# A change to a kernel

A Trainium2 kernel in Tile. Each change is traced through the code before it is run; then its result is given, and at the end why.

## The inputs

From the reference program:

~~~python
D_MODEL = 1024
BATCH = 1
SEQ = 1024
DEPTH = 1
HEAD_DIM = 64
A_Q_HEADS = 8
A_KV_HEADS = 2
A_WIDTH = A_Q_HEADS * HEAD_DIM
A_KV_WIDTH = A_KV_HEADS * HEAD_DIM
WINDOW = 128
BLOCK = 128
B_WIDTH = 256
B_BLOCKS = 4
B_BLOCK_DIM = B_WIDTH // B_BLOCKS
CONV_WIDTH = 4
LRU_C = 8.0
C_HEADS = 4
C_WIDTH = C_HEADS * HEAD_DIM
DECAY_RANK = 32
AICL_RANK = 32
VRES_RANK = 16
C_SHIFT_WIDTH = 3 * C_WIDTH + DECAY_RANK + AICL_RANK
GN_EPS = 64e-5
D_MIX = A_WIDTH + B_WIDTH + C_WIDTH
SPLIT_SIZES = (A_WIDTH, A_KV_WIDTH, A_KV_WIDTH, A_WIDTH,
               B_WIDTH, B_WIDTH,
               C_SHIFT_WIDTH, C_WIDTH)
D_IN = sum(SPLIT_SIZES)
LN_EPS = 1e-5
ALPHA = (2 * DEPTH) ** 0.25
BETA = (8 * DEPTH) ** -0.25
_first_inputs = first_inputs
_narrow_inputs = first_inputs
DEPTH_2 = 2
N_A = DEPTH_2 // 2
N_B = DEPTH_2 - N_A
N_META = 16
POOL_WINDOWS = (2, 4, 8, 16)
N_POOL_GROUPS = len(POOL_WINDOWS)
POOL_GROUP_DIM = D_MODEL // N_POOL_GROUPS
N_HEADS = 8
QK_NOPE_DIM = 128
def setup_inputs(seed=0):
    out = dict(first_inputs(seed))
    for name, value in second_inputs(seed + 1).items():
        if name != "x":
            out[name + "_2"] = value
    return out
def setup_inputs(seed=0):
    import zlib
    import numpy as np
    out = dict(_drawn_inputs(seed))
    spreads = {}
    factors = {'attn_sinks': 3.326,
     'meta_tokens_2': 3.48,
     'a_norm_2': 3.158,
     'a_scale_2': 3.119,
     'b_norm_2': 8.0,
     'b_q_norm_2': 8.0,
     'kv_norm_2': 8.0,
     'kv_lat_norm_2': 8.0,
     'router_g_bias_2': 22.047,
     'router_e_bias_2': 6.861}
    for name, (base, spread) in spreads.items():
        noise = np.random.default_rng([zlib.crc32(name.encode()), seed]).standard_normal(out[name].shape)
        drawn = base * np.exp(spread * noise) if base else spread * noise
        out[name] = __import__('jax').numpy.asarray(drawn.astype(out[name].dtype))
    for name, factor in factors.items():
        out[name] = (out[name] * factor).astype(out[name].dtype)
    return out
~~~

## The kernel

This version passes the check below. Parts that the changes do not touch are left out, as marked.

~~~python
import itertools
import numpy as np
from contextlib import ExitStack
import concourse.bacc as bacc
import concourse.bass as bass
import concourse.tile as tile
from concourse import mybir
from concourse._compat import with_exitstack
from concourse.bass_utils import run_bass_kernel_spmd
F32 = mybir.dt.float32
F32R = mybir.dt.float32r
BF16 = mybir.dt.bfloat16
# ... lines 13 to 16 left out
PSUM = bass.MemoryType.PSUM
DRAM = bass.MemoryType.DRAM
D = 1024
S = 1024
NMETA = 16
L = S + NMETA
NT = 9
# ... lines 24 to 78 left out
def setup(K, ctx, cst):
    nc, tc = K.nc, K.tc
    K.const = ctx.enter_context(tc.tile_pool(name="const", bufs=1))
    K.small = K.moec = K.work = K.wring = None
    K.dram = ctx.enter_context(tc.tile_pool(name="dram", bufs=1, space=DRAM))
    K.ident = K.const.tile([128, 128], F32, name="ident")
    nc.scalar.dma_start(K.ident, cst["ident"])
    vec = K.const.tile([128, sum(n for _, n in VECTORS)], F32, name="vec")
    nc.scalar.dma_start(vec, K.A["vec"])
    K.vec = {}
    o = 0
    for name, n in VECTORS:
        K.vec[name] = vec[:, o:o + n]
# ... lines 92 to 94 left out
    nc.scalar.dma_start(base, cst["base"])
# ... lines 96 to 99 left out
    K.upper_b = K.const.tile([128, 128], BF16, name="upper_b")
    nc.vector.tensor_copy(K.upper_b, K.upper)
    K.ones_b = K.const.tile([128, 128], BF16, name="ones_b")
    nc.vector.memset(K.ones_b, 1.0)
    K.mhalf = K.const.tile([128, 1], F32, name="mhalf")
    nc.vector.memset(K.mhalf, -0.5)
    K.rank8 = K.const.tile([128, 8], F32, name="rank8")
    nc.vector.tensor_scalar(K.rank8, K.iota[:, 0:8], -1.0, 8.0, op0=ALU.mult, op1=ALU.add)
    K.rank4 = K.rank8[:, 4:8]
    K.hn_d = [K.dram.tile([moe_rows(l)[0], D], F32, name=f"hn_d{l}") for l in range(2)]
    K.y_d = [K.dram.tile([2 * moe_rows(l)[0], D], F32, name=f"y_d{l}") for l in range(2)]
CH = 32
NCH = S // CH
# ... lines 113 to 119 stand in the diff
    c = {}
    c["bones"] = (p[:, None] // 64 == p[None, :] // 64).astype(f)
    sm = np.ones((128, 256), f)
    sm[:, ::CH] = 0
    c["scanm"] = sm
    h, s = (p % 64) // 32, p % 32
    t = np.arange(32)
    m = np.zeros((128, 2, 2, 32), f)
    for a in range(2):
        for g in range(2):
            ok = (s[:, None] < t[None, :]) if a == 0 else (s[:, None] <= t[None, :])
            m[:, a, g, :] = (h[:, None] == g) & ok
    c["maskg"] = m.reshape(128, 128)
# ... lines 133 to 141 stand in the diff
    nc.tensor.matmul(out, lhsT=l[0], rhs=r[1], start=False, stop=False)
    nc.tensor.matmul(out, lhsT=l[1], rhs=r[0], start=False, stop=stop)
def split(nc, src, hi, lo, scale=None):
    if scale is None:
        nc.scalar.activation(hi, src, AF.Copy)
    else:
        nc.scalar.activation(hi, src, AF.Copy, scale=scale)
    if scale is None:
# ... lines 150 to 156 stand in the diff
    def add(w, prio, gen, wait=0.0):
        w.n += 1
        w.streams.append([prio, w.n, w.t + wait, gen])
        w.streams.sort(key=lambda x: x[:2])
    def run(w, until):
        while not until():
            late = []
            for s in list(w.streams):
                if s[2] > w.t + 1e-6:
                    late.append(s[2])
# ... lines 167 to 172 left out
                if r is not None:
# ... lines 174 to 179 left out
class First:
    def __init__(f, K, cst):
        f.K = K
# ... lines 183 to 185 left out
        f.cst = {}
        n = sum(w for _, w in FIRST_CONST)
        t = c.tile([128, n], F32, name="cfirst")
        nc.scalar.dma_start(t, cst["first"])
        o = 0
        for name, w in FIRST_CONST:
            f.cst[name] = t[:, o:o + w]
            o += w
        v = f.v = K.vec
        hb = c.tile([128, 6, 2], F32, name="vhb")
# ... lines 196 to 209 left out
        f.d_in = d.tile([5, 256, S], F32, name="d_in")
        f.d_op = d.tile([5, 256, S], F32, name="d_op")
        f.d_n = d.tile([4, NCH, 32, 32], F32, name="d_n")
        f.d_z = d.tile([4, NCH, 32, 32], F32, name="d_z")
    def load_x(f):
        nc, K = f.nc, f.K
        f.xT = (f.arena[:, 0:8192].rearrange("p (j t) -> p j t", j=8).bitcast(F32R),
                f.arena[:, 8192:16384].rearrange("p (j t) -> p j t", j=8).bitcast(F32R))
        f.have_x = 0
        for i in range(8):
            x = f.io.tile([128, D], F32, name="x_in", tag="x_in", bufs=4)
            nc.sync.dma_start(x, f.A["x"][0, i * 128:(i + 1) * 128, :])
            for a in range(2):
                tp = f.ps.tile([128, 4, 128], F32, name="tpx", tag=("tpp", "rg")[a])
                for j in range(4):
                    nc.tensor.transpose(tp[:, j, :], x[:, (4 * a + j) * 128:(4 * a + j + 1) * 128], K.ident)
                ix = (slice(None), slice(4 * a, 4 * a + 4), slice(i * 128, (i + 1) * 128))
                split(nc, tp, f.xT[0][ix], f.xT[1][ix])
                if a:
                    f.have_x = i + 1
                yield 0.43, 0.3
    def wload(f, cols):
        nc = f.nc
        raw = f.wp.tile([128, 8, 128], F32, name="wraw", tag="wraw", bufs=1)
        m = 0
        for c0, n in cols:
            nc.sync.dma_start(raw[:, :, m:m + n], f.A["w_in"][0][:, c0:c0 + n].rearrange("(j p) c -> p j c", p=128))
            m += n
        hi = f.wp.tile([128, 8, 128], F32R, name="whi", tag="whi", bufs=2)
        lo = f.wp.tile([128, 8, 128], F32R, name="wlo", tag="wlo", bufs=2)
        nc.scalar.activation(hi[:, :, :m], raw[:, :, :m], AF.Copy)
        f.lo_eng.tensor_tensor(lo[:, :, :m], raw[:, :, :m], hi[:, :, :m].bitcast(F32), op=ALU.subtract)
        return hi, lo, m
    def mtiles(f, items):
        nc = f.nc
        nxt = f.wload(items[0][0])
        for k, (cols, make, ready) in enumerate(items):
            while ready is not None and not ready():
                yield None
            sink = make()
            hi, lo, m = nxt
            if k + 1 < len(items):
                nxt = f.wload(items[k + 1][0])
            for h in range(2):
                while f.have_x < 4 * h + 4:
                    yield None
                ps = f.ps.tile([128, 512], F32, name="pm", tag="acc", bufs=2)
                t = slice(h * 512, (h + 1) * 512)
                for j in range(8):
                    mm3(nc, ps[:m], (hi[:, j, :m], lo[:, j, :m]), (f.xT[0][:, j, t], f.xT[1][:, j, t]),
                        start=j == 0, stop=j == 7)
                    if j == 7:
                        sink(h, ps[:m])
                    yield 0.65, 0.0
    def shifted(f, B, mucol, m, then):
        nc, v = f.nc, f.v
        cs = B.tile([128, S + 1], F32, name="cs", tag="cs", bufs=1)
        nc.gpsimd.memset(cs[:, 0:1], 0.0)
        def sink(h, ps):
            nc.scalar.activation(cs[:m, 1 + h * 512:513 + h * 512], ps, AF.Copy)
            if h:
                d = B.tile([128, S], F32, name="csd", tag="csd", bufs=1)
                nc.gpsimd.tensor_tensor(d[:m], cs[:m, 0:S], cs[:m, 1:S + 1], op=ALU.subtract)
                xs = B.tile([128, S], F32, name="xs", tag="xs", bufs=2)
                nc.vector.scalar_tensor_tensor(xs[:m], d[:m], v["mu"][:m, mucol:mucol + 1], cs[:m, 1:S + 1], op0=ALU.mult,
                                               op1=ALU.add)
                then(xs)
        return sink
    def c_items(f, B):
        nc = f.nc
        def low(wl):
            nc.scalar.activation(wl[0:32], wl[0:32], AF.Tanh)
            x3 = [B.tile([96, S], F32R, name=f"x3{i}", bufs=1) for i in range(2)]
            for i, x in enumerate(x3):
                r, o = slice(32 * i, 32 * i + 32), slice(32 - 32 * i, 64 - 32 * i)
                nc.scalar.activation(x[r], wl[r], AF.Copy)
                nc.vector.tensor_tensor(x[o], wl[r], x[r].bitcast(F32), op=ALU.subtract)
                nc.gpsimd.tensor_copy(x[64:96], wl[r])
            f.W.add(1, f.low_rank(B, x3), 12.0)
        items = [([(C_C + 768, 64)], lambda: f.shifted(B, 6, 64, low), None)]
        for n, c0, m0 in ((2, 256, 2), (3, 0, 0), (4, 512, 4)):
            for q in range(2):
                def put(xs, n=n, q=q):
                    nc.scalar.dma_start(f.d_in[n, q * 128:(q + 1) * 128, :], xs)
                items.append(([(C_C + c0 + q * 128, 128)], lambda q=q, m0=m0, put=put: f.shifted(B, m0 + q, 128, put), None))
        return items
    def low_rank(f, B, x3):
        nc, v = f.nc, f.v
        w3 = B.tile([96, 2, 256], F32R, name="w3", bufs=1)
        raw = B.tile([96, 2, 256], F32, name="w2", bufs=1)
# ... lines 300 to 318 left out
    def prep(f, P, u):
        nc, K, v = f.nc, f.K, f.v
        ts = slice(u * 256, (u + 1) * 256)
        W = [128, 2, 256]
        T = lambda n, b=1: P.tile(W, F32, name="p_" + n, tag="p_" + n, bufs=b)
# ... lines 324 to 336 left out
        sq = P.tile(W, F32, name="p_sq", tag="p_w", bufs=3)
        nc.scalar.activation(sq, kk, AF.Square)
        yield 0.0, 6.0
        ps = f.ps.tile([128, 512], F32, name="pk", tag="rs")
        nc.tensor.matmul(ps, lhsT=f.cst["bones"], rhs=fl(sq), start=True, stop=True)
        nc.scalar.activation(fl(sq), ps, AF.Sqrt, bias=f.e12)
        nc.vector.reciprocal(sq, sq)
        tt(kk, kk, sq, op=ALU.mult)
# ... lines 345 to 351 left out
        ps = f.ps.tile([128, 512], F32, name="pb", tag="rs")
        nc.tensor.matmul(ps, lhsT=f.cst["bones"], rhs=fl(t), start=True, stop=True)
        bon = T("bon")
        stt(fl(bon), ps, 0.5, fl(vv), op0=ALU.mult, op1=ALU.mult)
# ... lines 356 to 358 left out
            nc.vector.tensor_tensor_scan(Ls[:, q, :], f.cst["scanm"], sg[:, q, :], 0.0, ALU.mult, ALU.add)
        e = P.tile(W, F32, name="p_e", tag="p_w", bufs=3)
        gt(sg, Ls, sg, op=ALU.subtract)
        nc.scalar.activation(e, sg, AF.Exp, scale=-HC)
# ... lines 363 to 365 left out
        nc.scalar.activation(e2, Ls, AF.Exp, scale=-HC)
# ... lines 367 to 370 left out
        nc.scalar.activation(e3, Ls, AF.Exp, scale=HC)
# ... lines 372 to 375 left out
        yield 0.86, 7.0
        pn = f.ps.tile([128, 8, 32], F32, name="pn", tag="rc")
        for c in range(8):
            t = slice(c * CH, (c + 1) * CH)
            for q in range(2):
                for h in range(2):
                    rows = slice(h * 64, h * 64 + 64)
                    o = 32 * (2 * q + h)
                    nc.tensor.matmul(pn[o:o + 32, c, :], lhsT=a[rows, q, t], rhs=kk[rows, q, t], start=True, stop=True)
        n1 = P.tile([128, 8, 32], F32, name="n1", tag="n1", bufs=1)
        nc.scalar.activation(n1, pn, AF.Copy)
# ... lines 387 to 389 left out
        yield 1.0, 0.0
    def solve(f, P):
# ... lines 392 to 398 left out
        for i in range(31):
            sh = [128, i + 1, 31 - i]
            t = tmp[:, :i + 1, i + 1:]
            nc.vector.tensor_tensor(t, x[:, :i + 1, i:i + 1].to_broadcast(sh), n[:, None, i, i + 1:].to_broadcast(sh), op=ALU.mult)
            nc.vector.tensor_tensor(x[:, :i + 1, i + 1:], x[:, :i + 1, i + 1:], t, op=ALU.add)
        nc.gpsimd.dma_start(f.d_z.rearrange("g c j t -> (g c) j t"), x)
    def chain_init(f, R):
        nc = f.nc
        f.bk = []
# ... lines 408 to 423 stand in the diff
        ars = R.tile([128, 2, 2, 128], F32, name="ars", tag="ars", bufs=2)
        bon = R.tile([128, 2, 128], F32, name="bon", tag="bon", bufs=2)
        for i in range(2):
            nc.sync.dma_start(c2[:, i], sh(i))
            nc.sync.dma_start(ars[:, :, i], sh(2 + i))
        nc.sync.dma_start(bon, sh(4))
        cv = R.tile([128, 2, 128], F32, name="cv", tag="cv", bufs=1)
        nc.sync.dma_start(cv, f.d_in[4, :, ts].rearrange("(q p) t -> p q t", p=128))
        for q4 in range(4):
            nc.sync.dma_start(zb[32 * q4:32 * q4 + 32, :, q4, :], f.d_z[q4, g * 4:(g + 1) * 4].rearrange("c j t -> j c t"))
        cp = lambda o, i: nc.scalar.activation(o, i, AF.Copy)
        for h in range(2):
            rows = slice(64 * h, 64 * h + 64)
            pq = lambda t: t[rows].rearrange("p q (c t) -> p c q t", c=4)
# ... lines 438 to 448 stand in the diff
        yield 0.0, 5.0
# ... lines 450 to 466 stand in the diff
        def local_b(i):
            g, c = divmod(i, 4)
            bk, ars = f.bk[g % 2][0], loads[g][0]
            cs = slice(c * CH, (c + 1) * CH)
            st = f.ps.tile([128, 512], F32, name="rg", tag="rg")
            gps = st[:, 0:128].rearrange("p (q x t) -> p q x t", q=2, x=2)
            for q in range(2):
                nc.tensor.matmul(gps[:, q], lhsT=bk[:, c, 2 * q:2 * q + 2].rearrange("p x h t -> p (x h t)"),
                                 rhs=ars[:, q, :, cs], start=True, stop=True)
            ge = R.tile([128, 2, 2, 2, 32], F32, name="ge", tag="ge", bufs=2)
            for q in range(2):
                nc.vector.tensor_tensor(ge[:, q], gps[:, q][:, :, None, :].to_broadcast([128, 2, 2, 32]), mask, op=ALU.mult)
            return ge
        X, bkt = local_a(0)
        yield 0.5, 0.0
        ge = local_b(0)
        yield 0.22, 1.0
# ... lines 484 to 490 stand in the diff
            S0 = f.S
            SP = R.tile([128, 2, 64], F32, name="SP", tag="SP", bufs=2)
            nc.gpsimd.tensor_tensor(SP, S0, f.pc[:, :, i][:, :, None].to_broadcast([128, 2, 64]), op=ALU.mult)
            e = f.ps.tile([128, 512], F32, name="re", tag="rg")[:, 0:64]
            for q in range(2):
                o = slice(64 * q, 64 * q + 64)
                kr = slice(64, 128) if q == 0 else slice(0, 64)
                nc.tensor.matmul(e[o], lhsT=fh(ar[:, c, q, 0]), rhs=S0[:, q, :], start=True, stop=False)
                nc.tensor.matmul(e[o], lhsT=fh(ge[kr, q, 0]), rhs=X[kr, q, :], start=False, stop=True)
            es = R.tile([128, 64], F32, name="es", tag="es", bufs=2)
            nc.vector.tensor_copy(es, e)
            yield 0.3, 0.0
            more = i + 1 < NCH
            if more:
                local = local_a(i + 1)
                yield 0.5, f.gap[2]
            else:
                yield 0.0, 0.6
            d = f.ps.tile([128, 512], F32, name="rd", tag="rc")[:, 0:64]
            nc.tensor.matmul(d, lhsT=zb[:, c].rearrange("p q t -> p (q t)"), rhs=es, start=True, stop=True)
            nc.vector.tensor_copy(X[0:64, 0, :], d[0:64])
            nc.scalar.activation(X[64:128, 1, :], d[64:128], AF.Copy)
            yield 0.1, 0.0
            if more:
                ge1 = local_b(i + 1)
                yield 0.22, f.gap[0]
            else:
                yield 0.0, 0.7
            s = f.ps.tile([128, 512], F32, name="rx", tag="rs")[:, 0:128].rearrange("p (q v) -> p q v", q=2)
            for q in range(2):
                nc.tensor.matmul(s[:, q, :], lhsT=bkt[:, q, :], rhs=X[:, q, :], start=True, stop=True)
            f.S = R.tile([128, 2, 64], F32, name="S1", tag="S", bufs=3)
            for q in range(2):
                nc.vector.scalar_tensor_tensor(f.S[:, q, :], s[:, q, :], f.pc[:, q, i:i + 1], SP[:, q, :],
                                               op0=ALU.mult, op1=ALU.add)
            yield 0.2, 0.0
            yp = f.ps.tile([128, 512], F32, name="ry", tag="rc")[:, 0:64]
            for q in range(2):
                o = slice(64 * q, 64 * q + 64)
                nc.tensor.matmul(yp[o], lhsT=fh(ar[:, c, q, 1]), rhs=S0[:, q, :], start=True, stop=False)
                nc.tensor.matmul(yp[o], lhsT=fh(ge[:, q, 1]), rhs=X[:, q, :], start=False, stop=True)
            nc.scalar.activation(yall[:, c, :], yp, AF.Copy)
            if c == 3:
                f.W.add(1, f.chain_out(R, g, loads.pop(g)))
            yield 0.3, f.gap[1]
            if more:
# ... lines 537 to 550 stand in the diff
        nc.vector.tensor_scalar(var, var, 1.0 / 64, 64e-5, op0=ALU.mult, op1=ALU.add)
# ... lines 552 to 570 stand in the diff
        def sink(h, ps):
            t = f.wp.tile([128, 512], F32, name="st", tag="st", bufs=1)
            nc.scalar.activation(t, ps, AF.Tanh, scale=0.5)
            nc.vector.scalar_tensor_tensor(f.y[:, m, h * 512:(h + 1) * 512], t, 1.0, ps, op0=ALU.add, op1=ALU.mult)
        return cols, lambda: sink, None
    def lru_item(f, P, q):
        nc = f.nc
        def make():
            xb = P.tile([128, S + 3], F32, name="xb", tag="xb", bufs=1)
            nc.gpsimd.memset(xb[:, 0:3], 0.0)
            def sink(h, ps):
                nc.scalar.activation(xb[:, 3 + h * 512:515 + h * 512], ps, AF.Copy)
                if h:
                    f.xb.append(xb)
            return sink
        return [(C_XB + q * 128, 128)], make, lambda: f.conv == 2 * q
    def lru(f, P):
        nc, K, v = f.nc, f.K, f.v
        stt = nc.vector.scalar_tensor_tensor
        gw = P.tile([128, 2, 2, 128], F32, name="gw", bufs=1)
        nc.scalar.dma_start(gw, f.A["gw"])
        for q in range(2):
            while len(f.xb) <= q:
                yield None
            xb = f.xb[q]
            prev = 0.0
            for h in range(2):
                t0 = h * 512
                T = lambda n, b=1: P.tile([128, 512], F32, name="u_" + n, tag="u_" + n, bufs=b)
                xc = T("xc", 2)
                nc.scalar.activation(xc, xb[:, t0 + 3:t0 + 515], AF.Identity, scale=v["conv_w"][:, q, 3:4],
                                     bias=v["conv_b"][:, q:q + 1])
                for w in (2, 1, 0):
                    stt(xc, xb[:, t0 + w:t0 + w + 512], v["conv_w"][:, q, w:w + 1], xc, op0=ALU.mult, op1=ALU.add)
                f.conv += 1
                yield 0.0, 5.0
                th = []
                for g in range(2):
                    ps = f.ps.tile([128, 512], F32, name="pg", tag=("sc", "oo")[g])
                    nc.tensor.matmul(ps, lhsT=gw[:, g, q, :], rhs=xc, start=True, stop=True)
                    t = T(f"th{g}")
                    nc.scalar.activation(t, ps, AF.Tanh, scale=0.5, bias=v["hb"][:, 2 + g, q:q + 1])
                    th.append(t)
# ... lines 614 to 617 left out
                nc.scalar.activation(la, la, AF.Tanh, scale=-1.0)
# ... lines 619 to 622 left out
                stt(t2, t2, 0.5, xc, op0=ALU.mult, op1=ALU.mult)
                nc.vector.tensor_tensor_scan(xc, a, t2, prev, ALU.mult, ALU.add)
                prev = xc[:, 511:512]
                y = f.y[:, 4 + q, t0:t0 + 512]
                stt(y, xc, 0.5, y, op0=ALU.mult, op1=ALU.mult)
                yield 1.72, 2.0
# ... lines 629 to 639 stand in the diff
            f.W.add(2, f.v_by_token(h, t), 1.0)
        return [([(C_K, 128)], lambda: ksink, None), ([(C_V, 128)], lambda: vsink, None)]
    def v_by_token(f, h, t):
        nc = f.nc
        tp = f.ps.tile([128, 4, 128], F32, name="tpv", tag="tpp")
        for i in range(4):
            nc.tensor.transpose(tp[:, i, :], t[:, i * 128:(i + 1) * 128], f.K.ident)
        nc.scalar.activation(f.vt[:, 4 * h:4 * h + 4, :], tp, AF.Copy)
        yield 0.43, 0.0
# ... lines 649 to 657 stand in the diff
                lambda: f.scored >= 8 * (m - 1))
    def swa(f, P):
# ... lines 660 to 685 stand in the diff
            nc.scalar.activation(sm[:, 1, :], sm[:, 1, :], AF.Exp)
            for g in range(2):
# ... lines 688 to 693 stand in the diff
            b0 = 1 if n == 0 else 0
            tp = f.ps.tile([128, 2, 2, 128], F32, name="tpp", tag="tpp")
            for g in range(2):
                for c in range(b0, 2):
                    nc.tensor.transpose(tp[:, g, c, :], s_of[b][:, g, c * 128:(c + 1) * 128], K.ident)
            pT = P.tile([128, 2, 2, 128], F32, name="pT", tag="pT", bufs=2)
            nc.scalar.activation(pT[:, :, b0:], tp[:, :, b0:], AF.Copy)
            return pT
        def values(b, pT):
# ... lines 703 to 751 stand in the diff
            else:
                nc.sync.dma_start(raw, wo[j * 128:(j + 1) * 128, :])
            split(nc, raw, f.whi[:, j, :], f.wlo[:, j, :])
    def out_proj(f, P, h):
        nc, K, A = f.nc, f.K, f.A
        whi, wlo = f.whi, f.wlo
        g = P.tile([128, 2, D], F32, name="lng", bufs=1)
        nc.scalar.dma_start(g[:, 0, :], A["ln_g"][0][None, :].to_broadcast([128, D]))
        nc.scalar.dma_start(g[:, 1, :], A["ln_b"][0][None, :].to_broadcast([128, D]))
        for i in range(8):
            ts = slice(i * 128, (i + 1) * 128)
            ys = [P.tile([128, 8, 128], F32R, name=n, tag=n, bufs=2) for n in ("yhi", "ylo")]
            split(nc, f.y[:, :, ts], ys[0], ys[1])
            x = h[i + 1]
            nc.sync.dma_start(x, A["x"][0, ts, :])
            for c in range(2):
                cs = slice(c * 512, c * 512 + 512)
                ps = f.ps.tile([128, 512], F32, name="po", tag="acc", bufs=2)
                for j in range(8):
                    mm3(nc, ps, (ys[0][:, j, :], ys[1][:, j, :]), (whi[:, j, cs], wlo[:, j, cs]), start=j == 0, stop=j == 7)
                nc.vector.scalar_tensor_tensor(x[:, cs], x[:, cs], ALPHA, ps, op0=ALU.mult, op1=ALU.add)
            st = P.tile([128, 2, 6], F32, name="bst", tag="bst", bufs=2)
            for c in range(2):
                nc.vector.bn_stats(st[:, c, :], x[:, c * 512:c * 512 + 512])
            mv = P.tile([128, 4], F32, name="mv", tag="mv", bufs=2)
            nc.vector.bn_aggr(mv[:, 0:2], st)
            nc.vector.tensor_scalar(mv[:, 2:3], mv[:, 1:2], 1e-5, None, op0=ALU.add)
            nc.gpsimd.tensor_tensor(mv[:, 3:4], mv[:, 2:3], K.mhalf, op=ALU.pow)
            nc.vector.tensor_scalar(x, x, mv[:, 0:1], mv[:, 3:4], op0=ALU.subtract, op1=ALU.mult)
            nc.gpsimd.tensor_tensor(x, x, g[:, 0, :], op=ALU.mult)
            nc.gpsimd.tensor_tensor(x, x, g[:, 1, :], op=ALU.add)
    def run(f, ctx):
        nc, tc, K = f.nc, f.tc, f.K
        W = f.W = Weave()
        f.qT, f.xb, f.scored, f.done, f.prepped = {}, [], 0, 0, 0
        f.lru_done, f.conv = False, 0
        f.gap = GAPS
        never = lambda: not W.streams
        with ExitStack() as st:
            pool = lambda n, side="left": tc.tile_pool(name=n, bufs=1, side=side, reuse_waits="tile")
            f.ps = st.enter_context(tc.tile_pool(name="ps1", bufs=1, space=PSUM, reuse_waits="tile"))
            f.arena = st.enter_context(pool("arena")).tile([128, 16384], F32, name="arena", bufs=1)
            f.wp = st.enter_context(pool("wp"))
            yp = st.enter_context(pool("yp"))
            f.y = yp.tile([128, 8, S], F32, name="yT", bufs=1)
# ... lines 797 to 799 left out
            with tc.manual_schedule(engines={mybir.EngineType.PE}):
                with pool("Ekv", "right") as Ekv:
                    f.Q = Ekv
                    with pool("B") as B:
                        f.io = B
                        f.lo_eng = nc.gpsimd
                        W.add(0, f.load_x())
                        W.add(5, f.mtiles(f.c_items(B)))
                        W.run(never)
                    with pool("Cp") as P, pool("Dp", "right") as Dp:
                        def prep():
                            for u in range(4):
                                yield from f.prep(P, u)
                        q = [f.q_item(m) for m in range(4)]
                        W.add(5, f.mtiles([gb[0], f.lru_item(Dp, 0), gb[1], f.lru_item(Dp, 1)] + f.kv_items(Ekv)
                                          + [q[0], ga[0]] + gc + [q[1], ga[1], q[2], ga[2], q[3], ga[3]]))
                        W.add(1, prep(), 8.0)
                        W.add(2, f.lru(Dp))
                        W.run(lambda: f.prepped == 4 and f.lru_done)
                    with pool("bk", "right") as R0, pool("Ep", "right") as E:
                        with pool("Sp") as P:
                            f.solve(P)
                            f.chain_init(R0)
                            t1 = W.t + 30.0
                            f.lo_eng = nc.gpsimd
                            W.add(3, f.swa(E))
                            W.run(lambda: W.t >= t1)
# ... lines 827 to 842 left out
    nc.vector.tensor_tensor(eq, v, m.to_broadcast([128, NT, n]), op=ALU.is_equal)
# ... lines 844 to 846 left out
    nc.vector.tensor_tensor(out, eq, k.to_broadcast([128, NT, n]), op=ALU.is_equal)
# ... lines 848 to 883 left out
def moe_route(K, lay, lg):
    nc = K.nc
    sm, mc = K.small, K.moec
    T = lambda n, sh, p=sm, dt=F32: p.tile([128] + sh, dt, name=n, bufs=1)
# ... lines 888 to 902 left out
    both = T("both", [NT, 32], dt=BF16)
# ... lines 904 to 927 left out
    R = dict(pos=pos, rhs=rhs, cnt=cnti)
# ... lines 929 to 944 left out
    ps = K.ps_a.tile([128, 512], F32, name="pst", tag="acc")
# ... lines 946 to 955 left out
    row, z = (K.small.tile([128, 32], F32, name=n, tag=n, bufs=1) for n in ("trow", "tz"))
# ... lines 957 to 959 left out
    nc.vector.tensor_scalar(z, row, 0.0, BIG, op0=ALU.is_equal, op1=ALU.mult)
# ... lines 961 to 987 left out
    K.nc.gpsimd.indirect_dma_start(out=xg, out_offset=None, in_=K.hn_d[lay],
                                   in_offset=bass.IndirectOffsetOnAxis(ap=src, axis=0),
                                   bounds_check=moe_rows(lay)[0] - 1, oob_is_err=False)
    return xg
def expert(K, lay, w, xg, dst, y_d):
# ... lines 993 to 1016 left out
    py = K.ps_m.tile([128, 2, 512], F32, name="py", tag="py", bufs=1)
# ... lines 1018 to 1022 left out
    st = nc.gpsimd.indirect_dma_start(out=y_d, out_offset=bass.IndirectOffsetOnAxis(ap=dst, axis=0),
                                      in_=y, in_offset=None, bounds_check=2 * moe_rows(lay)[0] - 1, oob_is_err=False)
    for o in K.scat:
        K.tc.declare_no_dep(st.ins, o.ins, reason="other rows")
# ... lines 1027 to 1029 left out
def moe_experts(K, lay, lg, ahead):
# ... lines 1031 to 1033 left out
    with pool("mtab") as K.tabs:
        with pool("mrt") as K.small:
            R = moe_route(K, lay, lg)
# ... lines 1037 to 1138 left out
def bcast_row(K, P, src, name, n=D):
# ... lines 1140 to 1149 left out
def pool_mixer(K, P, cst, h, then):
# ... lines 1151 to 1153 left out
    sc = P.tile([128, D], F32, name="asc", tag="hna", bufs=3)
    nc.scalar.dma_start(sc, A["a_scale_2"][0][None, :].to_broadcast([128, D]))
    raw = P.tile([128, 2, D], F32, name="awraw", bufs=1)
    raw = raw.rearrange("p a (b d) -> p (a b) d", d=256).rearrange("p (g j) d -> p g j d", g=4)
    nc.sync.dma_start(raw, A["a_w_2"][0].rearrange("g (j p) d -> p g j d", p=128))
    s4 = sc.rearrange("p (g d) -> p g d", g=4)[:, :, None, :].to_broadcast([128, 4, 2, 256])
    nc.vector.tensor_tensor(raw, raw, s4, op=ALU.mult)
# ... lines 1161 to 1193 left out
class Mla:
    def __init__(m, K, cst):
        m.K, m.cst = K, cst
# ... lines 1197 to 1206 left out
    def gained(m, P, src, k, n, gain, name, bufs=1):
        nc = m.nc
        raw = P.tile([128, k, n], F32, name=name + "r", tag=name + "r", bufs=bufs)
# ... lines 1210 to 1225 left out
    def front_weights(m, P):
        nc, K, A, v = m.nc, m.K, m.A, m.v
        m.wf = []
        for src, c, gain in ((A["w_dkv_2"], 320, v["kv_norm_2"]), (A["b_w_dq_2"][0], 384, v["b_norm_2"])):
            hi, lo = (P.tile([128, 8, c], F32R, name=f"wf{n}{c}", bufs=1) for n in ("hi", "lo"))
            for a in range(2):
                raw = P.tile([128, 4, c], F32, name="wfr", tag="wfr", bufs=2)
# ... lines 1233 to 1236 left out
    def front(m, P, h, tiles):
        nc, K, A, v = m.nc, m.K, m.A, m.v
        m.rope = load_const(K, P, m.cst, ("rope",))["rope"]
        wkv, wq = m.wf
        for i in tiles:
# ... lines 1242 to 1268 left out
            ts = slice(t0, t0 + r)
# ... lines 1270 to 1284 left out
            ts = slice((i - 1) * 128, i * 128)
            split(nc, tp[:, 0:3, :], m.cqT[0][:, :, ts], m.cqT[1][:, :, ts])
    def k_proj(m, P, hd):
        nc, K = m.nc, m.K
        w = m.gained(P, m.A["w_uk_2"].rearrange("(j p) h d -> p j h d", p=128)[:, :, hd, :], 2, 128, m.v["kv_lat_norm_2"], "uk")
        kn = [P.tile([128, L], F32R, name=n, tag=n, bufs=2) for n in ("knhi", "knlo")]
        for k0, k1 in ((0, 348), (348, 694), (694, 1040)):
# ... lines 1292 to 1297 left out
    def q_weights(m, P, hd):
        nc, A = m.nc, m.A
        src = A["b_w_uq_2"][0].rearrange("(j p) h d -> p j h d", p=128)[:, :, hd, :]
        raw = P.tile([128, 3, 192], F32, name="uq", tag="uq", bufs=1)
# ... lines 1302 to 1309 left out
    def q_proj(m, P, w):
        nc, K = m.nc, m.K
        qn = [P.tile([128, S], F32R, name=n, tag=n, bufs=2) for n in ("qnhi", "qnlo")]
        for a in range(2):
            ts = slice(a * 512, (a + 1) * 512)
# ... lines 1315 to 1320 left out
    def r_proj(m, P, w):
        nc, K = m.nc, m.K
        qr = P.tile([128, S], F32R, name="qr", tag="qr", bufs=2)
        for a in range(2):
            ts = slice(a * 512, (a + 1) * 512)
# ... lines 1326 to 1337 left out
    def v_proj(m, P, pr, tiles, part=None):
        nc, K = m.nc, m.K
# ... lines 1340 to 1344 left out
        vt, w = part
        for i in tiles:
            r = rows_of(i)
            ts = slice(tok0(i), tok0(i) + r)
# ... lines 1349 to 1354 left out
    def attention(m, P):
        nc, K, A, v = m.nc, m.K, m.A, m.v
# ... lines 1357 to 1365 left out
        vt = m.v_proj(P, 0, range(NT))[0]
        todo = None
        for hd in range(8):
            for p in range(4):
                pT = [P.tile([128, NT, 256], F32R, name=n, tag=n, bufs=2) for n in ("pThi", "pTlo")]
# ... lines 1371 to 1387 left out
            if hd < 7:
                kn, qn, qr = nk, nq, nr
                if hd % 2:
                    vt = nv[0]
        m.values(P, *todo)
    def values(m, P, hd, p, vt, pT):
        nc, K = m.nc, m.K
# ... lines 1395 to 1406 left out
    def softmax(m, P, i, qn, qr, kn, mk, idb, pT, q0):
        nc, K = m.nc, m.K
        n = tok0(i) + 128
        ts = slice((i - 1) * 128, i * 128)
# ... lines 1411 to 1416 left out
        sc = K.ps_s.tile([128, 2, 512], F32, name="sc", tag="sc")
# ... lines 1418 to 1421 left out
        k0 = 0
# ... lines 1423 to 1433 left out
        two = len(ch[:2])
# ... lines 1435 to 1452 left out
    def out_proj(m, P, h, then):
        nc, K, A = m.nc, m.K, m.A
        w = []
        for j in range(8):
            raw = P.tile([128, D], F32, name="woraw", tag="woraw", bufs=2)
            nc.gpsimd.dma_start(raw, A["b_w_o_2"][0][j * 128:(j + 1) * 128, :])
            w.append([P.tile([128, D], F32R, name=f"wo{n}{j}", bufs=1) for n in ("hi", "lo")])
            split(nc, raw, w[j][0], w[j][1])
        for i in range(8):
            ts = slice(i * 128, (i + 1) * 128)
# ... lines 1463 to 1488 left out
    K.ring = 3
    K.ps_a = K.pctx.enter_context(tc.tile_pool(name="ps_a", bufs=2, space=PSUM, reuse_waits="tile"))
    K.ps_t = K.pctx.enter_context(tc.tile_pool(name="ps_t", bufs=2, space=PSUM, reuse_waits="tile"))
    octx = ExitStack()
    K.ybufs = 2
# ... lines 1494 to 1518 left out
        K.ybufs = 4
# ... lines 1520 to 1523 left out
    K = Ctx()
    K.nc, K.tc, K.A = tc.nc, tc, A
# ... lines 1526 to 1528 left out
    K.pctx = ctx
# ... lines 1530 to 1536 left out
def kernel(**inputs):
# ... lines 1538 to 1544 left out
    cst = dict(constants())
# ... lines 1546 to 1555 left out
~~~

## The check

Each version is built for the chip and then run in the instruction-level simulator with its race detector on. The run must end, and the outputs must be finite and agree with the reference within bounds. A version can fail by a data race, a semaphore race, a deadlock, NaN or inf, wrong values, a read of memory that it has not written, or a refusal by the build. The simulator fills memory that was never written with NaN and refuses most reads of bytes that still belong to an earlier tile. Tile gives a tile its slot at its first write; tiles of one tag take their slots in the order in which the code first writes them, while other ready work may be reordered; a deadlock over slots is found when the kernel is built.

## Change 1, to the kernel above

~~~diff
--- before.py
+++ after.py
@@ -113,7 +113,7 @@
 HC = 0.5 * float(np.exp(-0.5))
 ALPHA = 2.0 ** 0.25
 C_Q, C_K, C_V, C_GA, C_XB, C_GB, C_C, C_GC = 0, 512, 640, 768, 1280, 1536, 1792, 2624
-FIRST_CONST = (("bones", 128), ("scanm", 256), ("maskg", 128), ("maskw", 256), ("i64", 64))
+FIRST_CONST = (("bones", 128), ("scanm", 256), ("maskg", 128), ("maskw", 256))
 def first_constants():
     f = np.float32
     p = np.arange(128)
@@ -133,9 +133,6 @@
     k = np.arange(256)
     d = p[:, None] + 128 - k[None, :]
     c["maskw"] = np.where((d >= 0) & (d < 128), 0.0, -1e30).astype(f)
-    i64 = np.zeros((128, 64), f)
-    i64[p, p % 64] = 1
-    c["i64"] = i64
     return {"first": np.concatenate([c[n] for n, _ in FIRST_CONST], 1)}
 def mm3(nc, out, l, r, start=True, stop=True):
     nc.tensor.matmul(out, lhsT=l[0], rhs=r[0], start=start, stop=False)
@@ -150,7 +147,7 @@
         nc.vector.tensor_tensor(lo, src, hi.bitcast(F32), op=ALU.subtract)
     else:
         nc.vector.scalar_tensor_tensor(lo, src, scale, hi.bitcast(F32), op0=ALU.mult, op1=ALU.subtract)
-GAPS = 0.6, 0.8, 0.2
+GAPS = 0.8, 1.2, 0.4
 class Weave:
     def __init__(w):
         w.t, w.streams, w.n = 0.0, [], 0
@@ -408,16 +405,15 @@
         for b in range(2):
             bk = R.tile([128, 4, 4, 2, 32], F32, name=f"bk{b}", bufs=1)
             ar = R.tile([128, 4, 2, 2, 2, 32], F32, name=f"ar{b}", bufs=1)
-            vb = R.tile([128, 4, 2, 2, 32], F32, name=f"vb{b}", bufs=1)
             zb = R.tile([128, 4, 4, 32], F32, name=f"zb{b}", bufs=1)
-            for t in (bk, ar, vb, zb):
+            for t in (bk, ar, zb):
                 nc.gpsimd.memset(t, 0.0)
-            f.bk.append((bk, ar, vb, zb))
+            f.bk.append((bk, ar, zb))
         f.S = R.tile([128, 2, 64], F32, name="S0", tag="S", bufs=3)
         nc.vector.memset(f.S, 0.0)
     def chain_load(f, R, g):
         nc = f.nc
-        bk, ar, vb, zb = f.bk[g % 2]
+        bk, ar, zb = f.bk[g % 2]
         ts = slice(g * 128, (g + 1) * 128)
         sh = lambda i: f.d_op[i, :, ts].rearrange("(q p) t -> p q t", p=128)
         c2 = R.tile([128, 2, 2, 128], F32, name="c2", tag="c2", bufs=1)
@@ -438,11 +434,10 @@
             cp(bk[rows, :, 0::3, h, :], pq(c2[:, 0]))
             cp(bk[rows, :, 1:3, h, :], pq(c2[:, 1]))
             for q in range(2):
-                cp(vb[rows, :, 1 - q, h, :], cv[rows, q].rearrange("p (c t) -> p c t", c=4))
                 for x in range(2):
                     nc.gpsimd.tensor_copy(ar[rows, :, q, x, h, :], ars[rows, q, x].rearrange("p (c t) -> p c t", c=4))
         yall = R.tile([128, 4, 64], F32, name="yall", tag="yall", bufs=2)
-        return ars, bon, yall
+        return ars, bon, yall, cv
     def chain(f, R):
         nc, K, v = f.nc, f.K, f.v
         loads = {0: f.chain_load(R, 0)}
@@ -450,17 +445,23 @@
         mask = f.cst["maskg"].rearrange("p (x h t) -> p x h t", x=2, h=2)
         def local_a(i):
             g, c = divmod(i, 4)
-            bk, ar, vb, zb = f.bk[g % 2]
+            bk, ar, zb = f.bk[g % 2]
             fb = lambda ap: ap.rearrange("p x h t -> p (x h t)")
             st = f.ps.tile([128, 512], F32, name="rs", tag="rs")
             tps = st[:, 0:256].rearrange("p (q k) -> p q k", q=2)
-            vps = st[:, 256:320]
-            nc.tensor.matmul(vps, lhsT=fb(vb[:, c]), rhs=f.cst["i64"], start=True, stop=True)
+            if c == 0:
+                vps = st[:, 256:512].rearrange("p (q v) -> p q v", q=2)
+                for q in range(2):
+                    nc.tensor.transpose(vps[:, q], loads[g][3][:, q], K.ident)
+                f.vt4 = R.tile([128, 2, 128], F32, name="vt4", tag="vt4", bufs=2)
+                nc.scalar.activation(f.vt4, vps, AF.Copy)
             for q in range(2):
                 nc.tensor.transpose(tps[:, q, :], fb(bk[:, c, 2 * q:2 * q + 2]), K.ident)
             X = R.tile([128, 2, 64], F32, name="X", tag="X", bufs=2)
-            nc.scalar.activation(X[0:64, 1, :], vps[0:64], AF.Copy)
-            nc.scalar.activation(X[64:128, 0, :], vps[64:128], AF.Copy)
+            for q in range(2):
+                for h in range(2):
+                    o = 64 * (1 - q) + 32 * h
+                    nc.gpsimd.tensor_copy(X[o:o + 32, q, :], f.vt4[32 * c:32 * c + 32, q, 64 * h:64 * h + 64])
             bkt = R.tile([128, 2, 128], F32, name="bkt", tag="bkt", bufs=2)
             nc.scalar.activation(bkt, tps, AF.Copy)
             return X, bkt
@@ -484,7 +485,7 @@
         fh = lambda ap: ap.rearrange("p h t -> p (h t)")
         for i in range(NCH):
             g, c = divmod(i, 4)
-            bk, ar, vb, zb = f.bk[g % 2]
+            bk, ar, zb = f.bk[g % 2]
             yall = loads[g][2]
             if c == 0 and g < 7:
                 loads[g + 1] = f.chain_load(R, g + 1)
@@ -537,14 +538,14 @@
                 (X, bkt), ge = local, ge1
     def chain_out(f, R, g, L):
         nc, K, v = f.nc, f.K, f.v
-        ars, bon, yall = L
+        bon, yall = L[1:3]
         ts = slice(g * 128, (g + 1) * 128)
         W = [128, 4, 64]
         mean = R.tile([128, 4, 1], F32, name="gmean", tag="gmean", bufs=2)
         nc.vector.tensor_reduce(mean, yall, AX.X, ALU.add)
         nc.vector.tensor_scalar(mean, mean, 1.0 / 64, None, op0=ALU.mult)
         nc.vector.tensor_tensor(yall, yall, mean.to_broadcast(W), op=ALU.subtract)
-        sq = R.tile(W, F32, name="gsq", tag="gsq", bufs=1)
+        sq = R.tile(W, F32, name="gsq", tag="yo", bufs=1)
         nc.gpsimd.tensor_tensor(sq, yall, yall, op=ALU.mult)
         var = R.tile([128, 4, 1], F32, name="gvar", tag="gvar", bufs=2)
         nc.vector.tensor_reduce(var, sq, AX.X, ALU.add)
@@ -552,19 +553,20 @@
         nc.gpsimd.tensor_tensor(var, var, K.mhalf[:, :, None].to_broadcast([128, 4, 1]), op=ALU.pow)
         nc.vector.tensor_tensor(yall, yall, var.to_broadcast(W), op=ALU.mult)
         yield 0.0, 7.0
+        yt = f.ps.tile([128, 2, 2, 2, 32], F32, name="yt", tag="tpp")
+        for a in range(2):
+            nc.tensor.transpose(yt[:, a].rearrange("p q h t -> p (q h t)"), yall[:, 2 * a:2 * a + 2].rearrange("p c v -> p (c v)"), K.ident)
+        y = R.tile([128, 2, 2, 2, 32], F32, name="yo", tag="yo", bufs=1)
+        for c in range(2):
+            for h in range(2):
+                nc.scalar.activation(y[64 * h:64 * h + 64, :, :, c, :],
+                                     yt[64 * c:64 * c + 64, :, :, h, :].rearrange("p a q t -> p q a t"), AF.Copy)
+        y = y.rearrange("p q a c t -> p q (a c t)")
         for q in range(2):
-            yt = f.ps.tile([128, 4, 32], F32, name="yt", tag="tpp")
-            for c in range(4):
-                for h in range(2):
-                    o = 32 * (2 * q + h)
-                    nc.tensor.matmul(yt[64 * h:64 * h + 64, c, :], lhsT=yall[o:o + 32, c, :],
-                                     rhs=K.ident[o:o + 32, o:o + 32], start=True, stop=True, tile_position=(o, 64 * h))
-            y = R.tile([128, 128], F32, name="yo", tag="yo", bufs=1)
-            nc.scalar.activation(y, yt.rearrange("p c t -> p (c t)"), AF.Identity, scale=v["hb"][:, 4, q:q + 1],
-                                 bias=v["hb"][:, 5, q:q + 1])
-            nc.gpsimd.tensor_tensor(y, y, bon[:, q], op=ALU.add)
-            nc.gpsimd.tensor_tensor(f.y[:, 6 + q, ts], y, f.y[:, 6 + q, ts], op=ALU.mult)
-            yield 0.3, 1.0
+            nc.vector.tensor_scalar(y[:, q], y[:, q], v["hb"][:, 4, q:q + 1], v["hb"][:, 5, q:q + 1], op0=ALU.mult, op1=ALU.add)
+        nc.gpsimd.tensor_tensor(y, y, bon, op=ALU.add)
+        nc.gpsimd.tensor_tensor(f.y[:, 6:8, ts], y, f.y[:, 6:8, ts], op=ALU.mult)
+        yield 0.22, 0.0
         f.done += 1
     def gate(f, cols, m):
         nc = f.nc
@@ -629,11 +631,17 @@
         f.lru_done = True
     def kv_items(f, P):
         nc, K = f.nc, f.K
-        f.kT = [P.tile([128, S], F32R, name=n, bufs=1) for n in ("kThi", "kTlo")]
+        f.kh = [P.tile([128, S], F32R, name=f"kh{g}", bufs=1) for g in range(2)]
+        f.kl = P.tile([128, S], F32R, name="kl", bufs=1)
         f.vt = P.tile([128, 8, 128], F32, name="vtok", bufs=1)
         f.vch = []
         def ksink(h, ps):
-            split(nc, ps, f.kT[0][:, h * 512:(h + 1) * 512], f.kT[1][:, h * 512:(h + 1) * 512])
+            t = slice(h * 512, (h + 1) * 512)
+            for g in range(2):
+                r = slice(64 * g, 64 * g + 64)
+                for o in range(2):
+                    nc.scalar.activation(f.kh[g][64 * o:64 * o + 64, t], ps[r], AF.Copy)
+                nc.vector.tensor_tensor(f.kl[r, t], ps[r], f.kh[g][r, t].bitcast(F32), op=ALU.subtract)
         def vsink(h, ps):
             t = f.wp.tile([128, 512], F32, name="vch", tag="st", bufs=1)
             nc.scalar.activation(t, ps, AF.Copy)
@@ -649,9 +657,14 @@
     def q_item(f, m):
         nc = f.nc
         def make():
-            qT = [f.Q.tile([128, S], F32R, name=n, tag=n, bufs=2) for n in ("qThi", "qTlo")]
+            qT = [f.Q.tile([128, S], F32R, name=n, tag=n, bufs=2) for n in ("qT0", "qT1")]
             def sink(h, ps):
-                split(nc, ps, qT[0][:, h * 512:(h + 1) * 512], qT[1][:, h * 512:(h + 1) * 512], scale=0.125)
+                t = slice(h * 512, (h + 1) * 512)
+                for g in range(2):
+                    r, o = slice(64 * g, 64 * g + 64), slice(64 - 64 * g, 128 - 64 * g)
+                    nc.scalar.activation(qT[g][r, t], ps[r], AF.Copy, scale=0.125)
+                    nc.vector.scalar_tensor_tensor(qT[g][o, t], ps[r], 0.125, qT[g][r, t].bitcast(F32), op0=ALU.mult,
+                                                   op1=ALU.subtract)
                 f.qT[m] = qT, h + 1
             return sink
         return ([(C_Q + m * 64, 64), (C_Q + 256 + m * 64, 64)], make,
@@ -660,26 +673,24 @@
         nc, K, v = f.nc, f.K, f.v
         W = f.W
         f.scored = 0
-        s_of, sm_of, at, ob_of = {}, {}, {}, {}
-        def scores(b, g):
+        s_of, at = {}, {}
+        def scores(b):
             m, n = divmod(b, 8)
             qT = f.qT[m][0]
-            kT = f.kT
             k0 = 128 if n == 0 else 0
-            if g == 0:
-                f.sc = f.ps.tile([128, 2, 256], F32, name="sc", tag="sc")
-                s_of[b] = P.tile([128, 2, 256], F32, name="s", tag="s", bufs=2)
-                sm_of[b] = P.tile([128, 5, 2], F32, name="sm", tag="sm", bufs=3)
-            sc, s, sm = f.sc, s_of[b], sm_of[b]
-            r = slice(64 * g, 64 * g + 64)
+            sc = f.ps.tile([128, 2, 256], F32, name="sc", tag="sc")
+            s = s_of[b] = P.tile([128, 2, 256], F32, name="s", tag="s", bufs=2)
+            sm = P.tile([128, 5, 2], F32, name="sm", tag="sm", bufs=3)
             kc = slice((n - 1) * 128 + k0, (n + 1) * 128)
             qc = slice(n * 128, n * 128 + 128)
-            mm3(nc, sc[:, g, k0:], (qT[0][r, qc], qT[1][r, qc]), (kT[0][r, kc], kT[1][r, kc]))
-            hd = 4 * g + m
-            nc.vector.tensor_tensor_reduce(s[:, g, k0:], sc[:, g, k0:], f.cst["maskw"][:, k0:], 1.0, v["sink"][:, hd:hd + 1],
-                                           ALU.add, ALU.max, sm[:, 0, g:g + 1])
-            if g == 0:
-                return
+            for g in range(2):
+                r = slice(64 * g, 64 * g + 64)
+                nc.tensor.matmul(sc[:, g, k0:], lhsT=qT[g][:, qc], rhs=f.kh[g][:, kc], start=True, stop=False)
+                nc.tensor.matmul(sc[:, g, k0:], lhsT=qT[g][r, qc], rhs=f.kl[r, kc], start=False, stop=True)
+            for g in range(2):
+                hd = 4 * g + m
+                nc.vector.tensor_tensor_reduce(s[:, g, k0:], sc[:, g, k0:], f.cst["maskw"][:, k0:], 1.0, v["sink"][:, hd:hd + 1],
+                                               ALU.add, ALU.max, sm[:, 0, g:g + 1])
             sk = v["sink"][:, m::4]
             nc.vector.tensor_tensor(sm[:, 1, :], sk, sm[:, 0, :], op=ALU.subtract)
             nc.vector.tensor_scalar(sm[:, 0, :], sm[:, 0, :], -1.0, None, op0=ALU.mult)
@@ -688,6 +699,8 @@
                 nc.scalar.activation(s[:, g, k0:], s[:, g, k0:], AF.Exp, bias=sm[:, 0, g:g + 1], accum_out=sm[:, 2, g:g + 1])
             nc.vector.tensor_tensor(sm[:, 2, :], sm[:, 2, :], sm[:, 1, :], op=ALU.add)
             nc.vector.reciprocal(sm[:, 3, :], sm[:, 2, :])
+            for g in range(2):
+                nc.vector.tensor_scalar(s[:, g, k0:], s[:, g, k0:], sm[:, 3, g:g + 1], None, op0=ALU.mult)
             f.scored = b + 1
         def turn(b):
             m, n = divmod(b, 8)
@@ -703,49 +716,36 @@
             m, n = divmod(b, 8)
             b0 = 1 if n == 0 else 0
             if n % 2 == 0:
-                f.oo = f.ps.tile([128, 2, 2, 128], F32, name="oo", tag="oo")
-            o = f.oo[:, 0, n % 2].rearrange("p (g d) -> p g d", g=2)
+                f.oo = f.ps.tile([128, 2, 128], F32, name="oo", tag="oo")
             for g in range(2):
+                r = slice(64 * g, 64 * g + 64)
                 for c in range(b0, 2):
-                    nc.tensor.matmul(o[:, g, :], lhsT=pT[:, g, c, :], rhs=f.vt[:, n - 1 + c, 64 * g:64 * g + 64], start=c == b0,
-                                     stop=c == 1)
-            ob = ob_of[b] = P.tile([128, 2, 64], F32, name="ob", tag="ob", bufs=2)
-            nc.vector.tensor_tensor(ob, o, sm_of[b][:, 3, :, None].to_broadcast([128, 2, 64]), op=ALU.mult)
-        def put(b):
-            m, n = divmod(b, 8)
-            nc.tensor.transpose(f.oo[:, 1, n % 2], ob_of[b].rearrange("p g d -> p (g d)"), K.ident)
+                    nc.tensor.matmul(f.oo[r, n % 2], lhsT=f.vt[:, n - 1 + c, r], rhs=pT[:, g, c, :], start=c == b0, stop=c == 1)
             if n % 2:
                 y = f.y[:, m, (n - 1) * 128:(n + 1) * 128]
-                nc.vector.scalar_tensor_tensor(y, f.oo[:, 1].rearrange("p b t -> p (b t)"), 0.5, y, op0=ALU.mult, op1=ALU.mult)
+                nc.vector.scalar_tensor_tensor(y, f.oo.rearrange("p b t -> p (b t)"), 0.5, y, op0=ALU.mult, op1=ALU.mult)
         for b in range(33):
             if b < 32:
                 m, n = divmod(b, 8)
                 while m not in f.qT or f.qT[m][1] < 1 + n // 4:
                     yield None
                 if n % 4 == 0:
-                    yield 0.0, 2.5
-                scores(b, 0)
-                yield 0.33, 1.0
-                scores(b, 1)
-                at[b] = W.t + 4.0
-                yield 0.33, max(0.0, at.get(b - 1, 0.0) - W.t - 0.33) if b else 4.0
+                    yield 0.0, 3.0
+                scores(b)
+                at[b] = W.t + 4.7
+                yield 0.43, max(0.0, at.get(b - 1, 0.0) - W.t - 0.43) if b else 4.7
             if b:
                 pT = turn(b - 1)
-                yield 0.43, 0.0
-                if b > 1:
-                    put(b - 2)
-                yield 0.22, 1.2
+                yield 0.43, 1.0
                 values(b - 1, pT)
-                yield 0.43, 0.3
-        yield 0.0, 1.0
-        put(31)
-        yield 0.22, 0.0
+                yield 0.86, 0.3
     def out_weights(f):
         nc = f.nc
         f.whi, f.wlo = (f.arena[:, 8192 * i:8192 * i + 8192].rearrange("p (j c) -> p j c", j=8).bitcast(F32R) for i in range(2))
         wo = f.A["w_out"][0]
         for j in range(8):
-            raw = f.wp.tile([128, D], F32, name="woraw", tag="wraw", bufs=1)
+            tag = ("wraw", "whi", "wlo")[j % 3]
+            raw = f.wp.tile([128, D], F32, name="woraw", tag=tag, bufs=1 if j % 3 == 0 else 2)
             if j < 4:
                 nc.sync.dma_start(raw[0:64], wo[j * 64:j * 64 + 64, :])
                 nc.sync.dma_start(raw[64:128], wo[256 + j * 64:256 + j * 64 + 64, :])
~~~

### Trace

1. The hunks, in order.
- `FIRST_CONST`, `first_constants`: `i64` leaves; `cfirst` loses 64 columns.
- `GAPS`: longer trace-time pauses.
- `chain_init`, `chain_load`: `vb` and its copies leave; `cv` (bufs=1) is returned as `loads[g][3]`.
- `local_a`: at c==0 two transposes of `cv` into `rs` columns 256:512; new `vt4` (bufs=2); four GpSimd copies fill `X`.
- `chain`: three-way unpack.
- `chain_out`: `sq` joins tag `yo`; two transposes into `tpp`, four ScalarE copies, one segment.
- `kv_items`, `q_item`: `kh[0..1]`, `kl`; `qT0/qT1` stack hi and lo on partitions.
- `scores`: four matmuls in a row into bank `sc`; `s` normalised.
- `values`: output already transposed in `oo`; `put` and `ob` leave; new yields.
- `out_weights`: `raw` rotates over `wraw`, `whi`, `wlo`.

2. Does `cv` with one slot outlive its new reader? `local_a(0)` reads `cv(0)` before the loop; `chain_load(R, 1)` comes at i=0. `local_a(4)` is traced at i=3 and `chain_load(R, 2)` at i=4. `local_a(28)` at i=27 reads `cv(7)`, loaded at i=24. Each new `cv` write follows the previous tile's transposes in trace order, so the manual PE order has no cycle. `loads.pop(g)` at c==3 removes g while `local_a(i + 1)` used g+1. `vt4(g)` is last read in `local_a(4g+3)`, before `vt4(g+1)` is written.

3. Is `X` the same? Old: `vps[(x h t), v] = cv[64h+v, 1-x, 32c+t]`, with x=0 going to `X[0:64, 1]` and x=1 to `X[64:128, 0]`. New: `vt4[tok, q, ch] = cv[ch, q, tok]` and `o = 64 * (1 - q) + 32 * h`. For q=0: o=64, 96. For q=1: o=0, 32. `X[o+t, q, v] = cv[64h+v, q, 32c+t]`, identical. The other two quarters are still written from `d`. For c=3 the source is `vt4[96:128]`, in bounds. Both operands are in SBUF and start on 32-partition boundaries. On a partition shift in a GpSimd copy the Trainium skill does not say; `nc.gpsimd.tensor_copy(x[64:96], wl[r])` shows that the build accepts that form, and a small doubt stays.

4. Bank `rs`: `vps` takes columns 256:512 and `tps` 0:256, 512 fp32, exactly one bank. Nothing accumulates there. The ScalarE read of `vps` and the following transposes are two engines on one tile's bank, which Tile serialises.

5. `chain_out`. `yall[(q h t), c, v]`; transposing chunks 2a, 2a+1 gives `yt[(c v), a, q, h, t]`. The copy gives `y[64h+v, q, a, c, t] = yt[64c+v, a, q, h, t]`, and `(a c t)` is token 64a+32c+t. This matches the old `y[64h+v, (c t)]` per q. The four (c, h) copies cover the whole of `y`. Scale then bias equals the old Identity activation; `bon` and `f.y[:, 6:8, ts]` are both [128, 2, 128]. Tag `yo`: `sq` and `y` are 1024 bytes each; `sq` is written and last read before `yield 0.0, 7.0`, and `y` lives wholly after it. One slot suffices, since neither is held across a yield.

6. Scores. `kh[g]` holds k-hi of head g in both halves; `qT[g][r]` is q-hi, `qT[g][o]` q-lo. The K=128 matmul gives (qhi+qlo)·khi; the K=64 one on rows r gives qhi·klo. These are the three terms of `mm3`. Every partition of `kh`, `kl` and `qT` is written by the sinks. Each VectorE op here that reads PSUM has one PSUM input and one SBUF tensor input. Group g=0 stops before g=1 starts, so the second `start=True` clears bits of a finished sum only.

7. Can the four matmuls collide in bank `sc`? The removed wait: formerly the VectorE reduce of g=0 stood between the rows 0:64 and rows 64:128 matmuls. The new order is full, rows 0:64, full, rows 64:128, all to partitions 0:128 of one bank. The Trainium skill, "PSUM — Partial Sum Buffer", warns that writes from different row tiles of one tiling mode into one bank and quadrant collide. The two 64-row matmuls are not neighbours: `lhsT=qT[1][:, qc]` uses all 128 rows and stands between them. The Trainium skill, "TensorE: Matmul & The Clock Gate", states that matmuls start and end in program order and ties their concurrency to distinct row groups; each adjacent pair here shares rows. The next block's matmuls get a new `sc` tile and follow the reduces. The printed order closes the suspicion; how the detector treats the non-adjacent pair is the residual risk.

8. `values`. `f.oo[r, n % 2]` = vᵀ·pT is [64 d, 128 queries] at partition 0 or 64, K=128, giving `[(g d), b, t]`, the layout `put` produced. For n=0, b0=1: only c=1, `f.vt[:, 0]`, and `s[:, g, 128:]` is what was normalised and transposed. For n=7: `f.vt[:, 6]`, `[:, 7]`. The odd block's `start` clears bits, not the even block's finished data. `s` has two live tiles, b-1 and b, for two slots. At b=32 the loop runs `turn(31)` and `values(31)`, so the last pair is stored.

9. The moved read of `f.y[:, m]`. Its writer is the sink of `ga[m]`, the item after `q[m]`. The old first read was `put(8m+1)` in trip 8m+3; the new one is `values(8m+1)` in trip 8m+2. No printed guard ties it to the gate; the weave clock decides. `q[m]` may start once `f.scored >= 8 * (m - 1)`, a full head ahead. A trip lasts about 3.7 to 4 with 1.72 of its own cost, leaving about 3.5 `mtiles` steps of 0.65; two 3.0 pauses add about 9. That is about 37 steps per head against the 32 needed, so the gate stays ahead on the printed streams. The chain's priority and the core of `Weave.run` are left out.

10. `out_weights`: `[128, D]` fp32 is 4096 bytes, equal to `[128, 8, 128]`; bufs 1, 2, 2 agree with `wload`. Each `raw` is freed by its own `split`. The call site is left out.

11. Space: `Ekv` +4096, const −256, `bk` −4096, `vt4` +2048, `gsq` and `yo` −512, `ob` −1024 bytes per partition. The chain phase grows by 256 bytes, the `B` and `Cp` phases by 3840. The total cannot be formed from the printed lines. PSUM tags are unchanged, each within one bank.

12. No fault is certain on the printed lines. The possible ones: SBUF space at build, the trace order of `ga[m]` against `values`, and the row tiles in `sc`. The riskiest new access is the rows 64:128 matmul into `sc`, closed by the full-row `lhsT=qT[g][:, qc]` matmul before it. The version is expected to pass, with moderate confidence.

Verdict before the run: it passes the check (chance of passing: 56 in 100).

### Result

The version failed with a data race.

~~~text
PsumBankConflict: PSUM bank conflict (core 0): PE WRITE(sc_1869) and the earlier PE WRITE(sc_1869) both use PSUM bank 4, partitions 0-31, and nothing orders them: the earlier instruction is PE instruction #976 and engine PE is only synchronized with PE instructions through #912. PSUM collision: two Tensor Engine matmuls from different row tiles (stationary operands at SBUF partitions 0 and 64, tiling mode 64x128) write the same PSUM bank quadrant (partitions 0-127 and 0-127) without ordering. The PE array runs different row tiles of one tiling mode concurrently; on trn2 this is NRT error 1004 (PSUM_COLLISION) at 4 or more fp32 columns per matmul and silently wrong sums at 1-2 columns.
Prior Instruction I-1873 :  PE Matmult out=[dt.float32@sc_1869_set+128:[[512, 128], [1, 128]]] in=[dt.float32r@kl_770_set:[[1024, 64], [1, 128]], dt.float32r@qT0_1475_set:[[1024, 64], [1, 128]]] start_tensor_calc=False stop_tensor_calc=True tile_size=(64, 128) tile_position=(0, 0) 
Current Instruction I-1875 :  PE Matmult out=[dt.float32@sc_1869_set+384:[[512, 128], [1, 128]]] in=[dt.float32r@kl_770_set+65536:[[1024, 64], [1, 128]], dt.float32r@qT1_1476_set+65536:[[1024, 64], [1, 128]]] start_tensor_calc=False stop_tensor_calc=True tile_size=(64, 128) tile_position=(64, 0)  update:S[PE_49]+=10
~~~

## Trying a fix

Both lines of the message are matmuls of `scores`: I-1873 reads `f.kl` at partition 0 with `qT[0]` (g=0), I-1875 reads it at partition 64 with `qT[1]` (g=1). Offsets 128 and 384 are `k0` in the two halves of one `sc` bank. Step 7 let the full-row matmul between them close this, but it carries no wait, and for the check queue order does not order different row tiles of one tiling mode in one bank quadrant. The old code ran the VectorE reduce of g=0 between the groups; the second `for g` loop moved it behind all four. One repair is to put a wait between the two row tiles. Joining the loops restores it without a second bank; the printed tags already fill eight. The other printed 64-row pairs, such as `e` and `pn`, write different quadrants.

~~~diff
--- before.py
+++ after.py
@@ -688,5 +688,4 @@
                 nc.tensor.matmul(sc[:, g, k0:], lhsT=qT[g][:, qc], rhs=f.kh[g][:, kc], start=True, stop=False)
                 nc.tensor.matmul(sc[:, g, k0:], lhsT=qT[g][r, qc], rhs=f.kl[r, kc], start=False, stop=True)
-            for g in range(2):
                 hd = 4 * g + m
                 nc.vector.tensor_tensor_reduce(s[:, g, k0:], sc[:, g, k0:], f.cst["maskw"][:, k0:], 1.0, v["sink"][:, hd:hd + 1],
~~~

The reduce of g=0 waits for its matmuls, and the first matmul of g=1 waits for that reduce, because Tile serialises two engines on one bank. The rows 64:128 matmul is then ordered behind the rows 0:64 one. The next block waits on both reduces through its slot. No tile, yield or PSUM tag changes. The remaining risk is a fault hidden later: the gate of `f.y[:, m]` against `values`, or the slots in `out_weights`. Chance of passing: 84 in 100.

The patched version read memory that it had not written, or went out of bounds.

~~~text
RuntimeError: Attempt to read data for sbuf tensor yT_119 (id: 18) accessed memory that's uninitialized
~~~

### A second try, on top of the first

The bank conflict is gone; the joined loops did their work and a fault behind it shows. The message names only `yT`, the tile `f.y`, so the line is inferred. `values` multiplies into `f.y[:, m]` at odd n, whose first writer is the sink of `gate`. `put(1)` formerly ran in trip 3; `values(1)` now runs in trip 2. If the weave enters `swa` at the first half of `q[0]`, the gate half needs 16 more steps of 0.65, 10.4 in all; `values(1)` comes about 14 later, with some 5 of that spent in `swa`. Step 9 counted only the steady state. A repair has to tie read to writer: a counter set by the sink holds at any pace. `chain_out` likewise reads rows 6 and 7 unguarded, now both at once, so it is tied too.

~~~diff
--- before.py
+++ after.py
@@ -554,4 +554,6 @@
         nc.vector.tensor_tensor(yall, yall, var.to_broadcast(W), op=ALU.mult)
         yield 0.0, 7.0
+        while min(f.gated.get(6, 0), f.gated.get(7, 0)) < 1 + g // 4:
+            yield None
         yt = f.ps.tile([128, 2, 2, 2, 32], F32, name="yt", tag="tpp")
         for a in range(2):
@@ -575,4 +577,5 @@
             nc.scalar.activation(t, ps, AF.Tanh, scale=0.5)
             nc.vector.scalar_tensor_tensor(f.y[:, m, h * 512:(h + 1) * 512], t, 1.0, ps, op0=ALU.add, op1=ALU.mult)
+            f.gated[m] = h + 1
         return cols, lambda: sink, None
     def lru_item(f, P, q):
@@ -737,4 +740,7 @@
                 pT = turn(b - 1)
                 yield 0.43, 1.0
+                m, n = divmod(b - 1, 8)
+                while n % 2 and f.gated.get(m, 0) < 1 + n // 4:
+                    yield None
                 values(b - 1, pT)
                 yield 0.86, 0.3
@@ -785,4 +791,5 @@
         f.qT, f.xb, f.scored, f.done, f.prepped = {}, [], 0, 0, 0
         f.lru_done, f.conv = False, 0
+        f.gated = {}
         f.gap = GAPS
         never = lambda: not W.streams
~~~

Each guarded read is now traced after the sink that writes its half. The gate of head m stands right behind `q[m]` in the item list and has no visible wait on `swa`, so the guard cannot close a circle there. In `chain_out` a long hold could strain the two `yall` slots. The list `gc` is built on left-out lines and likely calls `gate` with 6 and 7; otherwise that guard never opens. Wrong values elsewhere remain possible. Chance of passing: 77 in 100.

The patched version passed the check.

The last run confirms that the kernel passes with both curbs on `f.y`; the patched version was not run on a chip. The patch cures both faults and gives up the run of four matmuls into `sc` without a VectorE reduce between them.

Try 2's "some 5 of that spent in `swa`" is false: the printed costs before `values(1)` are three times 0.43, twice 0.43 and 0.86, about 3.0. About 11.2 is left against 10.4, so the count proves no early read. Which guard was needed was not tested alone, and that `gc` uses `gate` was a guess at left-out lines.

## Why change 1 failed

The rule of the first fault comes from the message: two matmuls from different row tiles of one tiling mode into one bank quadrant need synchronisation, and queue order does not count. The 128-row matmul between them carries no wait. The VectorE `tensor_tensor_reduce` of g=0 protected the passing kernel.

The Trainium skill, "PSUM — Partial Sum Buffer", gives the collision on trn2 and leaves the synchronisation of row tiles to software. Whether a full-row matmul in between separates the pair on a chip is not run.

The second fault follows another rule: a read must be traced after the write that fills its bytes, and Tile cannot order it behind a write traced later. Before the change, on the printed lines, only the pace of the weave kept most reads of `f.y` in `put`, and those in `chain_out`, behind the sinks of their gates. The change altered that pace. The patched version ties both reads to `f.gated`; the runs do not tell which of the two came early.

The trace in hindsight. Step 7 found the right pair and the removed wait, then closed wrongly: "The two 64-row matmuls are not neighbours" and "The printed order closes the suspicion". It assumed that an intervening 128-row matmul acts as a barrier. The TensorE page it cited states that matmuls start and end in program order; the check asks for a wait or an explicit drain between the row tiles, and the PSUM page leaves that to software. The printed loop had four matmuls into one `sc` tile with no other engine's access between them, so nothing on `sc` could carry the wait. Step 12 repeated the error with "closed by the full-row `lhsT=qT[g][:, qc]` matmul".

Step 9 saw that "No printed guard ties it to the gate" and moved on with a rate per head. Its "about 3.5" steps holds only for a trip of 4: at 3.7, 1.98 is left for steps of 0.65, about 3, so a head gives about 33 to 37 steps against 32, and "so the gate stays ahead" does not follow. That left out the start of `swa`, where the lead is small, and the core of `Weave.run`. Step 5 checked the layout of `chain_out` but not the order of its reads of `f.y[:, 6:8, ts]` against their gates. The run of the first patch showed a read of `yT` before its write, and the version passed once both reads were guarded. The single byte counts of step 11 recount correctly, and the build accepted the space.

To carry over. When a change brings matmuls of one tiling mode on different row ranges (such as 0:64 and 64:128) into one PSUM bank and quadrant, or moves the reader that stood between them, look for a wait or an explicit drain between the two. TensorE queue order, or a full-row matmul in between, does not satisfy the check. When it moves a read in interleaved streams, look for a guard that ties the read to its writer; an estimate of pace is not one.
